# A change to a kernel

A Trainium2 kernel in Tile. Each change is traced through the code before it is run; then its result is given, and at the end why.

## The inputs

From the reference program:

~~~python
D_MODEL = 1024
BATCH = 1
SEQ = 1024
DEPTH = 1
N_MIXERS = 4
HEAD_DIM = 64
N_Q_HEADS = D_MODEL // HEAD_DIM
N_KV_HEADS = 4
GQA_GROUP = N_Q_HEADS // N_KV_HEADS
ATTN_Q_DIM = N_Q_HEADS * HEAD_DIM
ATTN_KV_DIM = N_KV_HEADS * HEAD_DIM
ATTN_IN_DIM = ATTN_Q_DIM + 2 * ATTN_KV_DIM
SWA_WINDOW = 128
SWA_BLOCK = 128
MOBA_BLOCK = 256
MOBA_TOP_K = 3
MOBA_Q_CHUNK = 64
GLA_HEADS = 4
GLA_KEY_DIM = D_MODEL // (2 * GLA_HEADS)
GLA_VAL_DIM = D_MODEL // GLA_HEADS
GLA_GATE_RANK = 16
GLA_GATE_TEMP = 16.0
GLA_IN_DIM = 2 * GLA_HEADS * GLA_KEY_DIM + 2 * GLA_HEADS * GLA_VAL_DIM + GLA_GATE_RANK
HGRN_EXPAND = 128
HGRN_HEADS = D_MODEL // HGRN_EXPAND
HGRN_KEY_DIM = HGRN_EXPAND
HGRN_VAL_DIM = D_MODEL // HGRN_HEADS
HGRN_IN_DIM = 4 * D_MODEL
LIN_CHUNK = 64
D_FF = ((8 * D_MODEL + 3 * 256 - 1) // (3 * 256)) * 256
RMS_EPS = 1e-6
kernel_name = 'hybrid_swa_moba_gla_hgrn2_trunk'
_drawn_inputs = setup_inputs
def setup_inputs(seed: int = 0) -> dict:
    key = jax.random.key(seed)
    ks = jax.random.split(key, 20)
    n_a, n_b, n_c, n_d = [(DEPTH - kind + N_MIXERS - 1) // N_MIXERS for kind in range(N_MIXERS)]
    def normal(k, shape):
        return jax.random.normal(k, shape, jnp.float32)
    def dense(k, shape, fan_in):
        return normal(k, shape) * (fan_in ** -0.5)
    def gain(k, shape):
        return 1.0 + 0.02 * normal(k, shape)
    return {
        'x': normal(ks[0], (BATCH, SEQ, D_MODEL)),
        'norm_mix': gain(ks[1], (DEPTH, D_MODEL)),
        'norm_ffn': gain(ks[2], (DEPTH, D_MODEL)),
        'swa_w_in': dense(ks[3], (n_a, D_MODEL, ATTN_IN_DIM), D_MODEL),
        'swa_sinks': 0.5 * normal(ks[4], (n_a, N_Q_HEADS)),
        'swa_w_out': dense(ks[5], (n_a, ATTN_Q_DIM, D_MODEL), ATTN_Q_DIM),
        'moba_w_in': dense(ks[6], (n_b, D_MODEL, ATTN_IN_DIM), D_MODEL),
        'moba_w_out': dense(ks[7], (n_b, ATTN_Q_DIM, D_MODEL), ATTN_Q_DIM),
        'gla_w_in': dense(ks[8], (n_c, D_MODEL, GLA_IN_DIM), D_MODEL),
        'gla_w_decay_up': dense(ks[9], (n_c, GLA_GATE_RANK, GLA_HEADS * GLA_KEY_DIM), GLA_GATE_RANK),
        'gla_b_decay': 0.1 * normal(ks[10], (n_c, GLA_HEADS * GLA_KEY_DIM)),
        'gla_out_norm': gain(ks[11], (n_c, GLA_VAL_DIM)),
        'gla_w_out': dense(ks[12], (n_c, GLA_HEADS * GLA_VAL_DIM, D_MODEL), GLA_HEADS * GLA_VAL_DIM),
        'hgrn_w_in': dense(ks[13], (n_d, D_MODEL, HGRN_IN_DIM), D_MODEL),
        'hgrn_lb_logits': 0.5 * normal(ks[14], (DEPTH, HGRN_HEADS * HGRN_KEY_DIM)),
        'hgrn_out_norm': gain(ks[15], (n_d, HGRN_VAL_DIM)),
        'hgrn_w_out': dense(ks[16], (n_d, HGRN_HEADS * HGRN_VAL_DIM, D_MODEL), HGRN_HEADS * HGRN_VAL_DIM),
        'ffn_w_gate_up': dense(ks[17], (DEPTH, D_MODEL, 2 * D_FF), D_MODEL),
        'ffn_w_down': dense(ks[18], (DEPTH, D_FF, D_MODEL), D_FF),
        'final_norm': gain(ks[19], (D_MODEL,)),
    }
def setup_inputs(seed=0):
    import zlib
    import numpy as np
    out = dict(_drawn_inputs(seed))
    spreads = {}
    factors = {'norm_mix': 5.393, 'norm_ffn': 3.905, 'final_norm': 22.731, 'swa_sinks': 33.859}
    for name, (base, spread) in spreads.items():
        noise = np.random.default_rng([zlib.crc32(name.encode()), seed]).standard_normal(out[name].shape)
        drawn = base * np.exp(spread * noise) if base else spread * noise
        out[name] = __import__('jax').numpy.asarray(drawn.astype(out[name].dtype))
    for name, factor in factors.items():
        out[name] = (out[name] * factor).astype(out[name].dtype)
    return out
~~~

## The kernel

This version passes the check below. Parts that the changes do not touch are left out, as marked.

~~~python
from contextlib import ExitStack
import numpy as np
import concourse.bass as bass
import concourse.tile as tile
from concourse import mybir
from concourse._compat import with_exitstack
from concourse.masks import make_identity
F32 = mybir.dt.float32
F32R = mybir.dt.float32r
AF = mybir.ActivationFunctionType
ALU = mybir.AluOpType
PSUM = bass.MemoryType.PSUM
DRAM = bass.MemoryType.DRAM
P = 128
T = 1024
D = 1024
NT = T // P
NK = D // P
HD = 64
NH = 16
NKV = 4
G = NH // NKV
FF = 2816
NF = FF // P
# ... lines 25 to 27 left out
def trunk_kernel(
# ... lines 29 to 37 left out
    w_dn: bass.AP,
    norm_fin: bass.AP,
    out: bass.AP,
):
# ... lines 42 to 46 left out
    w_dn = w_dn[0]
    out = out[0]
    def f(ap):
        return ap.bitcast(F32)
    def split(hi, lo, src, hi_eng, lo_eng):
        if hi_eng is nc.scalar:
            nc.scalar.activation(hi, src, AF.Copy)
        else:
            hi_eng.tensor_copy(hi, src)
        lo_eng.tensor_tensor(lo, src, f(hi), ALU.subtract)
    const = ctx.enter_context(tc.tile_pool(name="const", bufs=1))
    hpool = ctx.enter_context(tc.tile_pool(name="hpool", bufs=1))
    rows = ctx.enter_context(tc.tile_pool(name="rows", bufs=1, side="right", reuse_waits="tile"))
    wp = ctx.enter_context(tc.tile_pool(name="wp", bufs=3, side="right"))
    dram = ctx.enter_context(tc.tile_pool(name="scratch", bufs=1, space=DRAM))
    psg = ctx.enter_context(tc.tile_pool(name="psum_g", bufs=4, space=PSUM))
    psa = ctx.enter_context(tc.tile_pool(name="psum_a", bufs=4, space=PSUM))
    ident = const.tile([P, P], F32, name="ident")
    small = const.tile([P, 2 + 2 * NH + 8], F32, name="small")
    sink_bc, sink_neg = (small[:, 2 + i * NH : 2 + (i + 1) * NH] for i in range(2))
    qscale = small[:, 2 + 2 * NH :]
# ... lines 68 to 74 stand in the diff
        off = (n % 2) * P
        return HH[:, n // 2, :, p * G : (p + 1) * G, off : off + P]
    def row(name, tag):
        return rows.tile([P, D], F32, tag=tag, name=name, bufs={"xa": 4, "xb": 2, "wbc": 1}[tag])
    def stats(name):
        return rows.tile([P, 4], F32, tag="ssq", name=name, bufs=4)
    class Norm:
        def __init__(self, t, xt, w_row, key):
            self.t, self.xt, self.w_row, self.key = t, xt, w_row, key
        def scale(self, halves=False):
            key = f"{self.key}_{self.t}"
            self.xn = row(f"xn_{key}", "xb")
            ssq = stats(f"ssq_{key}")
            if halves:
                h = D // 2
                nc.scalar.activation(self.xn[:, :h], self.xt[:, :h], AF.Square, accum_out=ssq[:, 0:1])
                nc.vector.scalar_tensor_tensor(
                    self.xn[:, h:], self.xt[:, h:], 1.0, self.xt[:, h:], ALU.mult, ALU.mult, accum_out=ssq[:, 3:4]
                )
                nc.gpsimd.tensor_tensor(ssq[:, 0:1], ssq[:, 0:1], ssq[:, 3:4], ALU.add)
            else:
                nc.scalar.activation(self.xn, self.xt, AF.Square, accum_out=ssq[:, 0:1])
            nc.gpsimd.tensor_scalar(ssq[:, 1:2], ssq[:, 0:1], 1.0 / D, EPS, ALU.mult, ALU.add)
            nc.gpsimd.tensor_tensor(ssq[:, 2:3], ssq[:, 1:2], small[:, 0:1], ALU.pow)
            self.r = ssq[:, 2:3]
        def apply(self, parts=1):
            w = D // parts
            for i in range(parts):
                s = slice(i * w, i * w + w)
# ... lines 104 to 106 left out
        def transpose(self):
            self.pts = []
            for b in range(2):
                pt = psa.tile([P, 4, P], F32, tag="a", name=f"pt_{self.key}_{self.t}_{b}")
# ... lines 111 to 113 left out
                self.pts.append(pt)
        def store(self):
            slot, off = hslot(self.t)
            for b in range(2):
                hi = slot[:, 0, 4 * b : 4 * b + 4, off : off + P]
                lo = slot[:, 1, 4 * b : 4 * b + 4, off : off + P]
                split(hi, lo, self.pts[b], nc.scalar, nc.vector)
    class Weights:
        def __init__(self):
            self.jobs, self.nl, self.ns, self.lo = [], 0, 0, {}
            self.target, self.held = 0, False
        def add(self, key, shape, loader, lo_eng, alloc=None):
            alloc = alloc or (lambda shape, name: wp.tile(shape, F32R, tag="wc", name=name, bufs=3))
            self.jobs.append((key, shape, loader, lo_eng, alloc))
        def load(self, upto):
            while self.nl < min(upto, len(self.jobs)):
                key, shape, loader, _, _ = self.jobs[self.nl]
                raw = wp.tile([P] + shape, F32, tag="raw", name=f"raw_{key}", bufs=3)
                loader(raw)
                self.lo[self.nl] = raw
                self.nl += 1
        def split(self, upto):
            while self.ns < min(upto, len(self.jobs)):
                self.load(self.ns + 1)
                key, shape, _, lo_eng, alloc = self.jobs[self.ns]
                w = alloc([P, 2] + shape, f"wc_{key}")
                split(w[:, 0], w[:, 1], self.lo[self.ns], nc.scalar, lo_eng)
                self.lo[self.ns] = w
# ... lines 142 to 147 left out
        def get(self, i):
            self.split(i + 1)
            return self.lo[i]
    W = Weights()
    def cols(src, c0, cn=P):
        def go(raw):
            nc.sync.dma_start(raw, src[:, c0 : c0 + cn].rearrange("(k p) n -> p k n", p=P))
        return go
    def wo_rows(c, nh, raw):
        p, g = c // G, c % G
        for par in range(2):
            r0 = ((2 * p + par) * G + g) * HD
            nc.sync.dma_start(
                raw[par * HD : (par + 1) * HD],
                w_out[r0 : r0 + 2 * HD, nh * 512 : nh * 512 + 512].rearrange("(c d) n -> d c n", d=HD),
            )
    for half in range(2):
        for i in range(10):
            c0 = D + i * P if i < 2 else (i - 2) * P
            W.add(f"c{half}_{i}", [NK, P], cols(w_in, c0), nc.gpsimd)
    def add_wo(key, c, nh, eng, alloc=None):
        jobs[key, c // 2] = len(W.jobs)
        W.add(f"{key}_{nh}_{c}", [2, 512], lambda raw: wo_rows(c, nh, raw), eng, alloc)
    jobs = {}
    for nh in range(2):
        for c in range(0, 8, 2):
            add_wo(f"o0{nh}", c, nh, nc.gpsimd)
    for key, engs in (("oA", (nc.vector, nc.vector)), ("oB", (nc.vector, nc.gpsimd))):
        for c in range(0, 8, 2):
            for nh in range(2):
                add_wo(f"{key}{nh}", c, nh, engs[nh])
    class Stream:
        def __init__(self, gen):
            self.gen, self.late, self.done = gen, [], False
        def tick(self):
            ready = [e for e in self.late if e[0] <= 0]
            self.late = [[e[0] - 1, e[1]] for e in self.late if e[0] > 0]
            for e in ready:
                e[1]()
        def run(self, n):
            for _ in range(n):
                try:
                    delayed = next(self.gen)
                except StopIteration:
                    self.done = True
                    break
                if delayed:
                    self.late.append([6, delayed])
                self.tick()
        def finish(self):
            while not self.done:
# ... lines 199 to 202 left out
    def gemm_steps(ps, wc, half, ahead, delayed):
        hh = HH[:, 2 * half : 2 * half + 2]
        n = 0
        for k in range(NK):
            for wl, hl in ((0, 0), (0, 1), (1, 0)):
                nc.tensor.matmul(
                    ps, wc[:, wl, k], hh[:, :, hl, k, :], start=(n == 0), stop=(n == 3 * NK - 1)
# ... lines 210 to 214 left out
    vpool_cm = tc.tile_pool(name="vpool", bufs=1)
    vpool = vpool_cm.__enter__()
    VV = vpool.tile([P, NT, 2, 4, HD], F32R, name="VV")
    kpool_cm = tc.tile_pool(name="kpool", bufs=1, side="right")
    kpool = kpool_cm.__enter__()
    KH = kpool.tile([P, NKV, T], F32R, name="KH")
    KL = kpool.tile([P, NKV, T], F32R, name="KL")
    early_cm = tc.tile_pool(name="early", bufs=1)
    early = early_cm.__enter__()
    new_qst = [lambda name: early.tile([P, 2, 4, P], F32R, tag="qst", name=name, bufs=2)]
    def slope(h):
        return float(np.exp2(np.float32(-8.0 * (h + 1) / NH)))
    def qkv_steps(half):
        for i in range(10):
            ts_ = slice(half * 512, half * 512 + 512)
            j = half * 10 + i
            wc = W.get(j)
            ps = psg.tile([P, 512], F32, tag="g", name=f"pc_{half}_{i}")
            def evac(i=i, ps=ps, ts_=ts_):
                if i < 2:
                    for par in range(2):
                        r = slice(par * HD, par * HD + HD)
                        r2 = slice((1 - par) * HD, (1 - par) * HD + HD)
                        kv = 2 * i + par
                        nc.scalar.activation(KH[r, kv, ts_], ps[r], AF.Copy)
                        nc.vector.tensor_tensor(KL[r, kv, ts_], ps[r], f(KH[r, kv, ts_]), ALU.subtract)
# ... lines 241 to 243 left out
                kv, gp = (i - 2) // 2, (i - 2) % 2
                qst = new_qst[0](f"qst_{half}_{i}")
                pv = ps.rearrange("p (n q) -> p n q", n=4)
                qsc = qscale[:, i - 2 : i - 1]
                nc.scalar.activation(qst[:, 0], pv, AF.Copy, scale=qsc)
                nc.vector.scalar_tensor_tensor(qst[:, 1], pv, qsc, f(qst[:, 0]), ALU.mult, ALU.subtract)
                for gi in range(2):
                    src = f(qst[gi * HD : (gi + 1) * HD])
                    for hl in range(2):
                        row = hl if kv % 2 == 0 else 1 - hl
                        dst = q_dram[half][kv][row * HD : (row + 1) * HD, :, gp * 2 + gi]
                        nc.sync.dma_start(dst, src[:, hl])
            yield from gemm_steps(ps, wc, half, lambda j=j: W.want(j + 3), evac)
# ... lines 257 to 259 left out
    def load_x(t):
        xts[t] = row(f"x_{t}", "xa")
# ... lines 262 to 264 left out
    wv_raw = [wp.tile([P, 4, 256], F32, tag="raw", name=f"wv_raw_{i}", bufs=3) for i in range(2)]
# ... lines 266 to 292 left out
    def v_mm(t, part, order):
# ... lines 294 to 296 left out
        seq = [(0, hl, 4 * kh + k) for kh in range(2) for hl in range(2) for k in range(4)]
# ... lines 298 to 305 left out
        for par in range(2):
            nc.scalar.activation(vt[:, :, par, par, :], pv[:, :, par, :], AF.Copy)
        for par in range(2):
# ... lines 309 to 371 left out
    class Unit:
# ... lines 373 to 386 left out
        def scores(self):
            n, kv, b0, key = self.n, self.kv, self.b0, self.key
# ... lines 389 to 391 left out
            self.tt = att.tile([P, G, 2 * P], F32, tag="t", name=f"t_{key}", bufs=3)
            self.st = att.tile([P, 6, G], F32, tag="st", name=f"st_{key}", bufs=4)
            st = self.st
            for gp in range(2):
                ps = psa.tile([P, 2, 2 * P], F32, tag="a", name=f"s_{key}_{gp}")
# ... lines 397 to 407 left out
        def exps(self):
            st, b0 = self.st, self.b0
# ... lines 410 to 417 left out
        def normalise(self):
            st, b0 = self.st, self.b0
# ... lines 420 to 437 left out
        def values(self):
            self.po = psa.tile([P, G, P], F32, tag="a", name=f"po_{self.key}")
            cnt = 0
            for pr, blk in self.prs:
                for hl in range(2):
                    nc.tensor.matmul(
                        self.po,
                        VV[:, blk, self.p].rearrange("p (a b) d -> p a b d", a=2)[:, self.par],
# ... lines 446 to 450 left out
        def store_hi(self):
            slot = o_slot(self.n, self.p)
            nc.scalar.activation(slot[self.rows, 0], self.po[self.rows], AF.Copy)
        def store_lo(self):
            slot = o_slot(self.n, self.p)
            rows, orow = self.rows, self.orow
            nc.vector.tensor_tensor(slot[rows, 1], self.po[rows], f(slot[rows, 0]), ALU.subtract)
            nc.vector.tensor_tensor(slot[rows, 1], f(slot[rows, 1]), self.po[orow], ALU.add)
# ... lines 459 to 461 left out
    while not s0.done:
# ... lines 463 to 467 left out
    class Queue:
        def __init__(self):
            self.now, self.at = 0, []
        def put(self, when, step):
            self.at.append((self.now + when, len(self.at), step))
        def tick(self):
            self.now += 1
            ready = [e for e in self.at if e[0] <= self.now]
            self.at = [e for e in self.at if e[0] > self.now]
            for e in sorted(ready, key=lambda e: e[:2]):
                e[2]()
        def flush(self):
            while self.at:
                self.tick()
    def v4(ap):
        return ap.rearrange("p (k n) -> p k n", k=4)
# ... lines 484 to 488 left out
    def add_x(t, nh, ps):
        s = slice(nh * 512, nh * 512 + 512)
        nc.vector.tensor_tensor(xr[t][:, s], ps, xr[t][:, s], ALU.add)
    def square(t, nh, ps):
        s = slice(nh * 512, nh * 512 + 512)
        nc.scalar.activation(ps if t > 5 else junk, xr[t][:, s], AF.Square, accum_out=st2[t][:, nh : nh + 1])
    def store_x2(t, *halves):
        for nh in halves:
            s = slice(nh * 512, nh * 512 + 512)
            nc.sync.dma_start(x2_dram[t][:, s], xr[t][:, s])
    def rstd(t):
        st = st2[t]
        nc.gpsimd.tensor_scalar(st[:, 2:3], st[:, 0:1], 1.0 / D, EPS, ALU.mult, ALU.add)
        nc.gpsimd.tensor_scalar(st[:, 3:4], st[:, 1:2], 1.0 / D, st[:, 2:3], ALU.mult, ALU.add)
        nc.gpsimd.tensor_tensor(st[:, 2:3], st[:, 3:4], small[:, 0:1], ALU.pow)
# ... lines 504 to 507 left out
    def n_block(j, b):
        lo, up = slice(0, 512), slice(512, 1024)
        rows_, s = {"al": (0, lo), "au": (0, up), "bu": (1, up), 1: (0, lo), 3: (1, lo), 2: (1, up), 4: (0, up)}[b]
        src = t2_rows(j) if b == 2 else xn[2 * j + rows_][:, s]
        n = slice(j * P, j * P + P)
        a_, b_ = slice(0, P), slice(P, 2 * P)
        dst = {
            "al": lambda: HH[:, j, :, :4, a_], "au": lambda: HH[:, j, :, 4:, a_], "bu": lambda: HH[:, j, :, 4:, b_],
            3: lambda: HH[:, j, :, :4, b_], 1: lambda: HT[5][:, :, :, n], 2: lambda: HT[6][:, :, :, n],
            4: lambda: HT[4][:, :, :, n],
        }[b]()
        pt = psa.tile([P, 4, P], F32, tag="a", name=f"pt_b_{j}_{b}")
        for i in range(4):
            nc.tensor.transpose(pt[:, i, :], src[:, i * P : (i + 1) * P], ident)
        nc.scalar.activation(dst[:, 0], pt, AF.Copy)
        lows[j, b] = dst, pt
    lows = {}
    def n_low(j, b):
        dst, pt = lows.pop((j, b))
        nc.vector.tensor_tensor(dst[:, 1], pt, f(dst[:, 0]), ALU.subtract)
# ... lines 528 to 532 left out
    def n_sum(j, b, eng):
        xa, xb = xn[2 * j], xn[2 * j + 1]
        al, au, bl, bu, t2 = xa[:, :512], xa[:, 512:], xb[:, :512], xb[:, 512:], t2_rows(j)
        dst, p, q = {1: (al, bl, al), 3: (bl, bu, bl), 2: (t2, bu, al), 4: (au, au, t2)}[b]
        eng.tensor_tensor(dst, p, q, ALU.subtract)
    extra = {}
    def att_iter(i, stream, per):
# ... lines 540 to 544 left out
        def more(k):
            for fn in extra.get((i, k), ()):
# ... lines 547 to 552 left out
        more(0)
# ... lines 554 to 564 left out
        more(1)
# ... lines 566 to 570 left out
        more(2)
# ... lines 572 to 579 left out
    def wo_step_mm(pss, wt, half, c, nh, ci):
        p, g = c // G, c % G
        n = 0
        for i in range(4):
            o = o_slot(4 * half + i, p)
# ... lines 585 to 590 left out
    def out0_steps():
        for nh in range(2):
            pss = [psg.tile([P, 512], F32, tag="g", name=f"mo_0_{nh}_{i}") for i in range(4)]
            for c2 in range(4):
                j = 20 + nh * 4 + c2
                wt = W.get(j)
                for ci in range(2):
                    c = 2 * c2 + ci
                    for n in wo_step_mm(pss, wt, 0, c, nh, ci):
# ... lines 600 to 604 left out
                        if c == 7 and n % 3 == 0:
                            add_x(t, nh, pss[t])
                            yield lambda t=t, nh=nh, ps=pss[t]: square(t, nh, ps)
                        else:
                            yield None
        pss = [psg.tile([P, 512], F32, tag="g", name=f"mo_1_{i}") for i in range(4)]
        for c2 in range(4):
            for nh in range(2):
                j = 28 + c2 * 2 + nh
                wt = W.get(j)
                for ci in range(2):
                    c = 2 * c2 + ci
                    for i in range(2):
                        o = o_slot(4 + i, c // G)
                        ps = pss[2 * i + nh]
                        for n, (a, b) in enumerate(((0, 0), (0, 1), (1, 0))):
                            nc.tensor.matmul(
                                ps, o[:, a, c % G], wt[:, b, ci],
# ... lines 623 to 626 left out
                            if c == 7 and n == 2:
                                add_x(4 + i, nh, ps)
                                yield lambda i=i, nh=nh, ps=ps: square(4 + i, nh, ps)
                            else:
                                yield None
    raw_jobs, raws = [], {}
    class Raw:
        n = 0
        @staticmethod
        def load(upto):
            while Raw.n < min(upto, len(raw_jobs)):
                key, go = raw_jobs[Raw.n]
                raws[key] = gp.tile([P, 1024], F32, tag="raw", name="raw_" + "_".join(map(str, key)), bufs=5)
                go(raws[key])
                Raw.n += 1
        @staticmethod
        def done(key):
            raws.pop(key)
            Raw.freed += 1
            Raw.load(Raw.freed + 5)
        freed = 0
    def add_raw_gu(g, kh):
        c0 = (g % 2) * FF + (g // 2) * 2 * P
        def go(raw):
# ... lines 651 to 667 stand in the diff
        extra.setdefault((i, k), []).extend(fns)
    def load_wbc():
        nonlocal wbc
        wbc = row("wbc_ffn", "wbc")
        nc.sync.dma_start(wbc, norm_ffn[0].partition_broadcast(P))
    def swap_gp():
        nonlocal gp
        kpool_cm.__exit__(None, None, None)
        gp = ctx.enter_context(tc.tile_pool(name="gp", bufs=1, side="right", reuse_waits="tile"))
    gp = None
    ev(17, 0, load_wbc)
    for t in range(4):
        ev(24, 2, lambda t=t: store_x2(t, 0))
        ev(29, 2, lambda t=t: store_x2(t, 1))
    ev(30, 0, lambda: rstd(0), lambda: rstd(1))
    ev(30, 1, lambda: apply(0))
# ... lines 684 to 691 left out
    ev(33, 1, lambda: n_both(1, "au"), lambda: Raw.load(1))
    ev(33, 2, lambda: n_both(1, "bu"))
    for b in (1, 3, 2, 4):
        eng = nc.vector if b < 3 else nc.gpsimd
        ev(33, 1, lambda b=b, eng=eng: n_sum(0, b, eng))
        ev(34, 1, lambda b=b, eng=eng: n_sum(1, b, eng))
    ev(34, 1, lambda: Raw.load(2))
# ... lines 699 to 703 left out
    ht_cm = tc.tile_pool(name="ht", bufs=1, reuse_waits="tile")
    ht = ht_cm.__enter__()
    HT = {i: ht.tile([P, 2, 4, 512], F32R, name=f"HT{i}") for i in (6, 5, 4)}
    def moving(i, hl, k, j0, j1):
        if i in HT:
            return v4(HT[i][:, hl, k])[:, j0:j1]
        par, k0 = {1: (0, 0), 2: (0, 4), 3: (1, 4), 7: (1, 0)}[i]
        return HH[:, j0:j1, hl, k0 + k, par * P : par * P + P]
# ... lines 712 to 714 left out
    def new_ws(name):
        nonlocal ws_made, ws_pair
        m = ws_made % 9
        ws_made += 1
        if m < 3:
            return wp.tile([P, 2, 4, P], F32R, tag="raw", name=f"ws_{name}", bufs=3)
        if m % 2:
            ws_pair = wp.tile([P, 2, 2, 4, P], F32R, tag="wc", name=f"ws2_{name}", bufs=3)
            return ws_pair[:, 0]
        return ws_pair[:, 1]
    def ws_free(a):
        m = a % 9
        last = a - 9 if m < 3 or m % 2 == 0 else a - 8
        if last >= 0:
            return seq[last] in done
        return W.ns >= W_LAST - 2 + a if a < 3 else ob_done >= W_LAST - 2 + (a - 3) // 2
    order = (1, 6, 5, 7, 2, 4, 3)
    seq = [(0, 6), (0, 1), (0, 5), (0, 4), (1, 1), (1, 5), (0, 2), (0, 7), (0, 3)]
    seq += [(1, i) for i in (6, 2, 7, 4, 3)]
    head = [("h", *seq[i]) for i in range(6)] + [("l", *seq[i]) for i in range(4)]
    head += [("g", 0, 2), ("g", 0, 7), ("l", 1, 1), ("l", 1, 5), ("g", 0, 3)]
    head += [("g", 1, i) for i in (6, 2, 7, 4, 3)]
    for g in range(2, NG):
        seq += [(g, i) for i in order]
        head += [("g", g, i) for i in order]
    ws, sums, done = {}, {}, set()
    def new_sum(g, i):
        sums[g, i] = gp.tile([P, 4, P], F32, tag="sum", name=f"sum_{g}_{i}", bufs=4)
        return sums[g, i]
    def prep(item):
        steps = []
        g, i = item
        name = f"{g}_{i}"
        lk, hk = ("g", g, 0), ("g", g, 1)
        def blk(r, j):
            return v4(raws[lk if r == 0 else hk])[:, :, j * P : j * P + P]
        def tt(i, a, b, op):
            def go():
                x, y = a(), b()
                nc.gpsimd.tensor_tensor(new_sum(g, i), x, y, op)
            made.add((g, i))
            steps.append(go)
        if i in (5, 6) and (g, 1) not in made:
            tt(1, lambda: blk(0, 1), lambda: blk(1, 1), ALU.add)
        if i == 6:
            tt(2, lambda: sums[g, 1], lambda: blk(0, 0), ALU.subtract)
        elif i == 7:
            tt(3, lambda: blk(0, 0), lambda: blk(0, 1), ALU.subtract)
        elif i == 3:
            tt(4, lambda: blk(1, 0), lambda: sums[g, 2], ALU.subtract)
        src = {
# ... lines 766 to 768 left out
        def hi():
            ws[item] = w = new_ws(name)
            nc.scalar.activation(w[:, 0], src(), AF.Copy)
        def lo():
            w = ws[item]
            nc.vector.tensor_tensor(w[:, 1], src(), f(w[:, 0]), ALU.subtract)
            if i == 7:
                Raw.done(lk)
            if i == 3:
                Raw.done(hk)
        return steps + [hi, lo]
    made = set()
    nprep = 0
    def prep_more(n, spread):
        nonlocal nprep
        while n and nprep < len(seq) and ws_free(nprep):
            steps = prep(seq[nprep])
            for i, st in enumerate(steps):
                Q.put(1 + i * spread // len(steps), st)
            nprep += 1
            n -= 1
    Q = Queue()
    banks, p1s, us, gates, ups = {}, {}, {}, {}, {}
    def act_tile(g, f_):
        kp, u = g // 2, g % 2
        store = ups if u else gates
        if (kp, f_) not in store:
            store[kp, f_] = row(f"{'up' if u else 'gate'}_{kp}_{f_}", "xb" if u else "xa")
        return store[kp, f_]
    def finish(g, f_, half, ps=None):
        kp, u = g // 2, g % 2
        s = slice(half * 512, half * 512 + 512)
        gate = gates[kp, f_] if u else act_tile(g, f_)
        if u == 0:
            nc.scalar.activation(gate[:, s], gate[:, s] if ps is None else ps, AF.Silu)
            return
        if ps is None:
            nc.gpsimd.tensor_tensor(gate[:, s], gate[:, s], ups[kp, f_][:, s], ALU.mult)
# ... lines 807 to 815 stand in the diff
            nc.scalar.activation(p1s[g], banks[g, "A"], AF.Copy)
        def u(n):
            if n == 0:
                us[g] = row(f"u_{g}", "wbc")
            nc.vector.tensor_tensor(us[g][:, n * 512 : n * 512 + 512], banks[g, "B"], p1s[g], ALU.add)
        def c(bank, n, f_, half):
            dst = act_tile(g, f_)[:, half * 512 : half * 512 + 512]
            nc.vector.tensor_tensor(dst, banks[g, bank], us[g][:, n * 512 : n * 512 + 512], ALU.add)
        if i == 1:
            Q.put(4, p1)
            if g == 0:
                Q.put(6, lambda: u(0))
        elif i == 6:
            if g:
                Q.put(4, lambda: u(0))
        elif i == 7:
            Q.put(4, lambda: u(1))
            Q.put(8, lambda: c("C", 1, 1, 1))
            Q.put(12, lambda: finish(g, 1, 1))
            if g == 0:
                Q.put(13, lambda: c("D", 1, 1, 0))
                Q.put(16, lambda: finish(g, 1, 0))
        elif i == 2:
            Q.put(6, lambda: finish(g, 0, 0, banks[g, "A"]))
        elif i == 4:
            if g:
                Q.put(4, lambda: c("D", 1, 1, 0))
                Q.put(8, lambda: finish(g, 1, 0))
        elif i == 3:
            Q.put(4, lambda: c("C", 0, 0, 1))
            Q.put(8, lambda: finish(g, 0, 1))
    BANK = {1: ("A", psg, "g"), 2: ("A", psg, "g"), 6: ("B", psa, "a"), 7: ("B", psa, "a"),
            5: ("C", psg, "g"), 3: ("C", psg, "g"), 4: ("D", psa, "a")}
    def product(part, g, i):
        letter, pool, tag = BANK[i]
        first = i not in (2, 7, 3)
        if first and part != "l":
            banks[g, letter] = pool.tile([P, 512], F32, tag=tag, name=f"gu_{g}_{letter}")
        ps, w = banks[g, letter], ws[g, i]
        j0, j1 = {"g": (0, 4), "h": (0, 3), "l": (3, 4)}[part]
        n = 0
        for k in range(4):
            for wl, hl in ((0, 0), (0, 1), (1, 0)):
                nc.tensor.matmul(
                    v4(ps)[:, j0:j1], w[:, wl, k], moving(i, hl, k, j0, j1),
                    start=(first and part != "l" and n == 0), stop=(n == 11), skip_group_check=True,
                )
                n += 1
                Q.tick()
    opss = [psg.tile([P, 512], F32, tag="g", name=f"mo_2_{i}") for i in range(4)]
    def o_mm(i, c, nh, wt):
        o = o_slot(6 + i, c // G)
        for n, (a, b) in enumerate(((0, 0), (0, 1), (1, 0))):
# ... lines 869 to 872 left out
            Q.tick()
    def o_products():
        nonlocal ob_done
        for c2 in range(3):
            for nh in range(2):
                j = 36 + 2 * c2 + nh
                wt = W.get(j)
# ... lines 880 to 886 left out
        wts = [W.get(42), W.get(43)]
# ... lines 888 to 893 left out
    def at(when, fn, *a):
        Q.put(when, lambda: fn(*a))
# ... lines 896 to 906 left out
    at(24, Raw.load, 3)
    at(44, Raw.load, 4)
    at(64, Raw.load, 5)
# ... lines 910 to 913 left out
    for i, nh, w in ((0, 0, 80), (0, 1, 86), (1, 0, 92), (1, 1, 98)):
        at(w, add_x, 6 + i, nh, opss[2 * i + nh])
        at(w + 2, square, 6 + i, nh, opss[2 * i + nh])
    at(89, rstd, 6)
    at(101, rstd, 7)
    at(100, store_x2, 6, 0, 1)
    at(110, store_x2, 7, 0, 1)
    at(99, apply, 6)
    at(106, apply, 7)
    at(108, n_both, 3, "al")
    at(111, n_both, 3, "au")
    at(119, n_sum, 3, 1, nc.vector)
    at(120, n_block, 3, "bu")
    at(121, n_sum, 3, 3, nc.gpsimd)
    at(121, n_sum, 3, 2, nc.vector)
    at(122, n_low, 3, "bu")
# ... lines 930 to 961 stand in the diff
            prep_more(2, 11)
        product(*item)
# ... lines 964 to 981 stand in the diff
            fin[t] = stats(f"ssq_f_{t}"), row(f"sq_{t}", "xb")
        st, y = fin[t]
        a = acc[t]
        if t < NT - 1:
            if nh == 1:
                nc.scalar.activation(y, a, AF.Square, accum_out=st[:, 0:1])
                nc.gpsimd.tensor_scalar(st[:, 3:4], st[:, 0:1], 1.0 / D, EPS, ALU.mult, ALU.add)
                nc.gpsimd.tensor_tensor(st[:, 2:3], st[:, 3:4], small[:, 0:1], ALU.pow)
                if t > 0:
                    final_store(t - 1)
            return
        s = slice(nh * 512, nh * 512 + 512)
        nc.scalar.activation(row(f"junk_{nh}", "xa")[:, :512], a[:, s], AF.Square, accum_out=st[:, nh : nh + 1])
        if nh == 0:
            nc.gpsimd.tensor_scalar(st[:, 2:3], st[:, 0:1], 1.0 / D, EPS, ALU.mult, ALU.add)
            final_store(t - 1)
        nc.vector.tensor_tensor(y[:, s], a[:, s], wbc[:, s], ALU.mult)
        if nh == 0:
            return
        nc.gpsimd.tensor_scalar(st[:, 3:4], st[:, 1:2], 1.0 / D, st[:, 2:3], ALU.mult, ALU.add)
        nc.gpsimd.tensor_tensor(st[:, 2:3], st[:, 3:4], small[:, 0:1], ALU.pow)
        nc.vector.tensor_scalar(y[:, :512], y[:, :512], st[:, 2:3], None, ALU.mult)
        nc.sync.dma_start(out[t * P : (t + 1) * P, :512], y[:, :512])
        nc.scalar.activation(y[:, 512:], y[:, 512:], AF.Copy, scale=st[:, 2:3])
        nc.scalar.dma_start(out[t * P : (t + 1) * P, 512:], y[:, 512:])
    def final_store(t):
# ... lines 1008 to 1046 stand in the diff
    "x", "norm_mix", "norm_ffn", "swa_w_in", "swa_sinks", "swa_w_out", "ffn_w_gate_up", "ffn_w_down", "final_norm",
]
_OUTS = [((1, 1024, 1024), "float32")]
def kernel(**inputs):
    import numpy as _np
    import concourse.bacc as _bacc
    import concourse.tile as _tile
    from concourse import mybir as _mybir
    from concourse.bass_utils import run_bass_kernel_spmd as _run
    nc = _bacc.Bacc("TRN2", target_bir_lowering=False, num_devices=1)
    arrays, args = {}, []
    for name in _INS:
        a = _np.ascontiguousarray(inputs[name])
        arrays[f"in_{name}_dram"] = a
        args.append(nc.dram_tensor(f"in_{name}_dram", a.shape, _mybir.dt.from_np(a.dtype), kind="ExternalInput").ap())
    for i, (shape, dtype) in enumerate(_OUTS):
        dt = _mybir.dt.from_np(_np.dtype(dtype))
        args.append(nc.dram_tensor(f"out_{i}_dram", shape, dt, kind="ExternalOutput").ap())
# ... lines 1065 to 1068 left out
~~~

## The check

Each version is built for the chip and then run in the instruction-level simulator with its race detector on. The run must end, and the outputs must be finite and agree with the reference within bounds. A version can fail by a data race, a semaphore race, a deadlock, NaN or inf, wrong values, a read of memory that it has not written, or a refusal by the build. The simulator fills memory that was never written with NaN and refuses most reads of bytes that still belong to an earlier tile. Tile gives a tile its slot at its first write; tiles of one tag take their slots in the order in which the code first writes them, while other ready work may be reordered; a deadlock over slots is found when the kernel is built.

## Change 1, to the kernel above

~~~diff
--- before.py
+++ after.py
@@ -68,7 +68,10 @@
     HH = hpool.tile([P, 4, 2, NK, 2 * P], F32R, name="HH")
     q_dram = [[dram.tile([P, 4, G, P], F32, name=f"qs_{i}_{kv}") for kv in range(NKV)] for i in range(2)]
     x2_dram = [dram.tile([P, D], F32, name=f"x2s_{t}") for t in range(NT)]
-    act_dram = [dram.tile([P, T], F32, name=f"act_{c}") for c in range(NF)]
+    DROUNDS = (2, 2, 2, 3)
+    NPAIR = sum(DROUNDS)
+    actp_dram = [[dram.tile([P, T], F32, name=f"actp_{p}_{b}") for b in range(4)] for p in range(NPAIR)]
+    act_dram = {c: dram.tile([P, T], F32, name=f"act_{c}") for c in range(2 * NPAIR, NF)}
     def hslot(t):
         return HH[:, t // 2], (t % 2) * P
     def o_slot(n, p):
@@ -651,17 +654,21 @@
             src = w_gu[kh * 512 : kh * 512 + 512, c0 : c0 + 2 * P]
             nc.sync.dma_start(raw.rearrange("p (k n) -> p k n", k=4), src.rearrange("(k p) n -> p k n", p=P))
         raw_jobs.append((("g", g, kh), go))
-    def add_raw_act(c):
-        raw_jobs.append((("a", c), lambda raw: nc.sync.dma_start(raw, act_dram[c])))
-    def add_raw_dn(c):
-        raw_jobs.append((("d", c), lambda raw: nc.sync.dma_start(raw, w_dn[c * P : (c + 1) * P, :])))
+    def add_raw_act(key, src):
+        raw_jobs.append((key, lambda raw: nc.sync.dma_start(raw, src)))
     NG = NF
     for g in range(NG):
         add_raw_gu(g, 0)
         add_raw_gu(g, 1)
-    for c in range(NF):
-        add_raw_act(c)
-        add_raw_dn(c)
+    drounds = []
+    for n in DROUNDS:
+        at_ = drounds[-1][-1] + 1 if drounds else 0
+        drounds.append(range(at_, at_ + n))
+        for b in range(4):
+            for p in drounds[-1]:
+                add_raw_act(("s", p, b), actp_dram[p][b])
+    for c in act_dram:
+        add_raw_act(("a", c), act_dram[c])
     s2 = Stream(out0_steps())
     wbc = None
     def ev(i, k, *fns):
@@ -807,9 +814,30 @@
         else:
             nc.vector.tensor_tensor(gate[:, s], gate[:, s], ps, ALU.mult)
         acts[kp, f_] = acts.get((kp, f_), 0) + 1
-        if acts[kp, f_] == 2:
-            nc.sync.dma_start(act_dram[2 * kp + f_], gate)
+        if kp >= NPAIR:
+            if acts[kp, f_] == 2:
+                nc.sync.dma_start(act_dram[2 * kp + f_], gate)
+        elif acts[kp, f_] == 2 and acts.get((kp, 1 - f_), 0) == 2:
+            act_sums(kp)
     acts = {}
+    def act_sums(kp):
+        a, b = slice(0, 512), slice(512, 1024)
+        g0, g1, u0, u1 = gates[kp, 0], gates[kp, 1], ups[kp, 0], ups[kp, 1]
+        for i, (dst, x_, y_, op) in enumerate((
+            (u1[:, a], g0[:, b], g1[:, b], ALU.add),
+            (u0[:, b], g0[:, a], g0[:, b], ALU.subtract),
+            (u0[:, a], u1[:, a], g0[:, a], ALU.subtract),
+            (u1[:, b], g1[:, a], u0[:, a], ALU.subtract),
+        )):
+            Q.put(2 + 5 * i, lambda dst=dst, x_=x_, y_=y_, op=op: nc.gpsimd.tensor_tensor(dst, x_, y_, op))
+        def store():
+            rows_ = actp_dram[kp]
+            nc.sync.dma_start(rows_[0][:, a], g0[:, a])
+            nc.sync.dma_start(rows_[0][:, b], g1[:, a])
+            nc.sync.dma_start(rows_[3][:, a], g1[:, b])
+            nc.sync.dma_start(rows_[1], u0)
+            nc.sync.dma_start(rows_[2], u1)
+        Q.put(30, store)
     def after(g, i):
         def p1():
             p1s[g] = gp.tile([P, 512], F32, tag="p1", name=f"p1_{g}", bufs=1)
@@ -930,32 +958,111 @@
     at(123, n_sum, 3, 4, nc.vector)
     for b, w in ((1, 126), (2, 131), (3, 136), (4, 141)):
         at(w, n_both, 3, b)
-    slots = {}
-    def h_slot(par, k0):
-        return [HH[:, j, :, k0 : k0 + 4, par * P : par * P + P] for j in range(4)]
-    slots[1], slots[2], slots[4], slots[5] = h_slot(0, 0), h_slot(0, 4), h_slot(1, 0), h_slot(1, 4)
-    def d_steps(c, j):
-        key = ("a" if j < 2 else "d", c)
-        def src():
-            return v4(raws[key][:, (j % 2) * 512 : (j % 2) * 512 + 512])
+    slots = [HH[:, j, :, k0 : k0 + 4, par * P : par * P + P] for par, k0 in ((0, 0), (1, 0), (0, 4), (1, 4)) for j in range(4)]
+    DORDER = (1, 2, 6, 7, 5, 3, 4)
+    LAST4 = list(act_dram)
+    dops, d_slot, d_left = [], {}, {}
+    for ps_ in drounds:
+        for i in DORDER:
+            for p in ps_:
+                dops += [("s", i, p), ("w", i, p)]
+    for c in LAST4:
+        dops += [("c", c, 0), ("c", c, 2)]
+    dops += [("c", c, 3) for c in LAST4] + [("c", c, 1) for c in LAST4]
+    for o, op in enumerate(dops):
+        d_slot[op] = slots[o % 16]
+    d_done, ndop = set(), 0
+    w_raw, w_closed, w_next, w_pair = {}, set(), 0, None
+    G_OPS = len(seq)
+    def w_free(a):
+        m = a % 9
+        olds = (a - 9,) if m < 3 else (a - 9, a - 8) if m % 2 else ()
+        return all(seq[o] in done if o < G_OPS else o - G_OPS in w_closed for o in olds)
+    def w_more():
+        nonlocal w_next, w_pair
+        while w_next < NF and w_free(G_OPS + w_next):
+            c, m = w_next, (G_OPS + w_next) % 9
+            if m < 3:
+                raw = wp.tile([P, 1024], F32, tag="raw", name=f"wd_{c}", bufs=3)
+            elif m % 2:
+                w_pair = wp.tile([P, 2, 1024], F32, tag="wc", name=f"wd2_{c}", bufs=3)
+                raw = w_pair[:, 0]
+            else:
+                raw = w_pair[:, 1]
+            nc.sync.dma_start(raw, w_dn[c * P : (c + 1) * P, :])
+            w_raw[c] = raw
+            w_next += 1
+    t2_raw = {}
+    def d_steps(op):
+        kind, i, p = op
+        dst = d_slot[op]
+        steps, eng, end = [], nc.vector, None
+        if kind == "c":
+            half = slice((p % 2) * 512, (p % 2) * 512 + 512)
+            if p < 2:
+                key = ("a", i)
+                if key not in raws:
+                    return None
+                src = lambda: raws[key][:, half]
+                end = (lambda: Raw.done(key)) if p == 1 else None
+            else:
+                if i not in w_raw:
+                    return None
+                src = lambda: w_raw[i][:, half]
+                end = (lambda: w_closed.add(i)) if p == 3 else None
+        elif kind == "s":
+            b, h = {1: (0, 0), 2: (0, 1), 6: (1, 0), 7: (1, 1), 5: (2, 0), 3: (2, 1), 4: (3, 0)}[i]
+            key = ("s", p, b)
+            if key not in raws:
+                return None
+            src = lambda: raws[key][:, h * 512 : h * 512 + 512]
+            end = (lambda: Raw.done(key)) if h or b == 3 else None
+            eng = nc.gpsimd
+        else:
+            c0, c1 = 2 * p, 2 * p + 1
+            if c0 not in w_raw or c1 not in w_raw:
+                return None
+            b11, b12 = w_raw[c0][:, :512], w_raw[c0][:, 512:]
+            b21, b22 = w_raw[c1][:, :512], w_raw[c1][:, 512:]
+            def tt(dst, x_, y_):
+                return lambda: nc.gpsimd.tensor_tensor(dst, x_, y_, ALU.subtract)
+            def t2():
+                t2_raw[p] = gp.tile([P, 512], F32, tag="sum", name=f"t2_{p}", bufs=4)
+                nc.gpsimd.tensor_tensor(t2_raw[p], b22, b11, ALU.subtract)
+            if i == 6:
+                steps = [tt(b11, b12, b11), t2]
+            elif i == 7:
+                steps = [tt(b12, b22, b12)]
+            elif i == 4:
+                steps = [lambda: tt(b21, b21, t2_raw[p])()]
+            src = {
+                1: lambda: b11, 2: lambda: b21, 6: lambda: t2_raw[p], 7: lambda: b12, 5: lambda: b11,
+                3: lambda: b22, 4: lambda: b21,
+            }[i]
+            end = {5: lambda: w_closed.add(c0), 4: lambda: w_closed.add(c1)}.get(i)
         def hi():
-            if c in (0, 3):
-                slots.setdefault(c % 7, []).append(new_ws(f"d_{c}_{j}"))
-            nc.scalar.activation(slots[c % 7][j][:, 0], src(), AF.Copy)
+            nc.scalar.activation(dst[:, 0], v4(src()), AF.Copy)
         def lo():
-            w = slots[c % 7][j]
-            nc.vector.tensor_tensor(w[:, 1], src(), f(w[:, 0]), ALU.subtract)
-            if j % 2:
-                Raw.done(key)
-        return [hi, lo]
-    D_FIRST = {
-        6: ((0, 0),), 5: ((0, 1), (1, 0)), 4: ((0, 2), (1, 1)), 3: ((0, 3), (1, 2)), 2: ((1, 3), (2, 0)),
-        1: ((2, 1), (2, 2)), 0: ((2, 3),),
-    }
-    def d_prep(left):
-        for c, j in D_FIRST[left]:
-            for i, st in enumerate(d_steps(c, j)):
-                Q.put(1 + 3 * i, st)
+            eng.tensor_tensor(dst[:, 1], v4(src()), f(dst[:, 0]), ALU.subtract)
+            if end:
+                end()
+                w_more()
+        return steps + [hi, lo]
+    def d_more(n, spread):
+        nonlocal ndop
+        todo = []
+        while n and ndop < len(dops):
+            o = ndop
+            free = (NG - 1, (1, 7, 2, 3)[o // 4]) in done if o < 16 else dops[o - 16][1:] in d_done
+            steps = d_steps(dops[o]) if free else None
+            if steps is None:
+                break
+            todo.append(steps)
+            ndop += 1
+            n -= 1
+        total = sum(len(st) for st in todo)
+        for k, st in enumerate(st for steps in todo for st in steps):
+            Q.put(1 + k * spread // total, st)
     o_products()
     for n, item in enumerate(head):
         if Q.now >= 96 + 48:
@@ -964,18 +1071,51 @@
         if item[0] != "h":
             done.add(item[1:])
             after(*item[1:])
-        left = len(head) - 1 - n
-        if left < 7:
-            d_prep(left)
+        if len(head) - 1 - n < 7:
+            w_more()
+            d_more(2, 10)
     Q.flush()
     ht_cm.__exit__(None, None, None)
     accp = ctx.enter_context(tc.tile_pool(name="accp", bufs=1, reuse_waits="tile"))
     acc = [accp.tile([P, D], F32, name=f"acc_{t}") for t in range(NT)]
-    slots[6] = [accp.tile([P, 2, 4, P], F32R, name=f"dx_{i}") for i in range(4)]
+    y1 = [accp.tile([P, 512], F32, name=f"y1_{j}") for j in range(4)]
+    y7 = [accp.tile([P, 512], F32, name=f"y7_{j}") for j in range(4)]
     wbc = row("wbc_fin", "wbc")
-    for t in range(NT):
+    for t in (0, 2, 4, 6, 1, 3, 5, 7):
         nc.sync.dma_start(acc[t], x2_dram[t])
     nc.sync.dma_start(wbc, norm_fin.partition_broadcast(P))
+    def d_out(i, j):
+        a, b = slice(0, 512), slice(512, 1024)
+        return {
+            1: y1[j], 2: acc[2 * j][:, a], 6: acc[2 * j][:, b], 7: y7[j], 5: acc[2 * j + 1][:, b],
+            3: acc[2 * j][:, b], 4: acc[2 * j + 1][:, a],
+        }[i]
+    dbanks = {}
+    def d_product(r, i):
+        ps_ = drounds[r]
+        first = i in (1, 6, 5, 4)
+        bank = "X" if i in (1, 2, 5, 3) else "Y"
+        for j in range(4):
+            if first:
+                pool, tag = (psg, "g") if bank == "X" else (psa, "a")
+                dbanks[bank, j] = pool.tile([P, 512], F32, tag=tag, name=f"d_{r}_{i}_{j}")
+            ps = dbanks[bank, j]
+            n = 0
+            for p in ps_:
+                a_, d_ = d_slot["s", i, p], d_slot["w", i, p]
+                for a, b in ((0, 0), (0, 1), (1, 0)):
+                    nc.tensor.matmul(
+                        v4(ps), a_[:, a, j], d_[:, b], start=(first and n == 0), stop=(n == 3 * len(ps_) - 1),
+                        skip_group_check=True,
+                    )
+                    n += 1
+                    Q.tick()
+            def out_(ps=ps, dst=d_out(i, j)):
+                if r == 0 and i in (1, 7):
+                    nc.scalar.activation(dst, ps, AF.Copy)
+                else:
+                    nc.vector.tensor_tensor(dst, ps, dst, ALU.add)
+            Q.put(3, out_)
     fin = {}
     def final_norm(t, nh):
         if nh == 0:
@@ -1008,39 +1148,48 @@
         nc.vector.tensor_tensor(acc[t], acc[t], wbc, ALU.mult)
         nc.scalar.activation(acc[t], acc[t], AF.Copy, scale=fin[t][0][:, 2:3])
         nc.sync.dma_start(out[t * P : (t + 1) * P, :], acc[t])
-    ROUNDS = (3, 3, 4, 3, 3, 3, 3)
-    c0 = 0
-    for r, size in enumerate(ROUNDS):
-        cs = range(c0, c0 + size)
-        c0 += size
-        if r + 1 < len(ROUNDS):
-            more = [st for c in range(c0, c0 + ROUNDS[r + 1]) for j in range(4) for st in d_steps(c, j)]
-            for i, st in enumerate(more):
-                Q.put(1 + i * (48 * size - 8) // len(more), st)
-        for t in range(NT):
-            for nh in range(2):
-                pool, tag = (psg, "g") if nh else (psa, "a")
-                ps = pool.tile([P, 512], F32, tag=tag, name=f"d_{r}_{t}_{nh}")
-                s = slice(nh * 512, nh * 512 + 512)
-                n = 0
-                for c in cs:
-                    sl = slots[c % 7]
-                    a_, d_ = sl[t % 2], sl[2 + nh]
-                    for a, b in ((0, 0), (0, 1), (1, 0)):
-                        nc.tensor.matmul(
-                            v4(ps), a_[:, a, t // 2], d_[:, b],
-                            start=(n == 0), stop=(n == 3 * size - 1),
-                        )
-                        n += 1
-                        Q.tick()
-                def add(r=r, t=t, nh=nh, s=s, ps=ps):
-                    nc.vector.tensor_tensor(acc[t][:, s], ps, acc[t][:, s], ALU.add)
-                    if r == len(ROUNDS) - 1:
-                        final_norm(t, nh)
-                if t == NT - 1 and r == len(ROUNDS) - 1:
-                    add()
-                else:
-                    Q.put(4, add)
+    for r, ps_ in enumerate(drounds):
+        for i in DORDER:
+            w_more()
+            d_more(2 * len(ps_) + 1, 12 * len(ps_) - 3)
+            d_product(r, i)
+            for p in ps_:
+                d_done.add((i, p))
+    def y_sums(j):
+        a, b = slice(0, 512), slice(512, 1024)
+        lo, up = acc[2 * j], acc[2 * j + 1]
+        return [
+            lambda dst=dst, x_=x_: nc.gpsimd.tensor_tensor(dst, dst, x_, ALU.add)
+            for dst, x_ in ((lo[:, b], y1[j]), (y7[j], y1[j]), (up[:, a], y7[j]), (up[:, b], y7[j]))
+        ]
+    for j in range(4):
+        for k, st in enumerate(y_sums(j)):
+            Q.put(6 + 22 * j + 5 * k, st)
+    while ndop < len(dops):
+        w_more()
+        before = ndop
+        d_more(16, 4)
+        Q.tick()
+        assert ndop > before
+    for t in range(NT):
+        for nh in range(2):
+            pool, tag = (psg, "g") if nh else (psa, "a")
+            ps = pool.tile([P, 512], F32, tag=tag, name=f"dl_{t}_{nh}")
+            s = slice(nh * 512, nh * 512 + 512)
+            n = 0
+            for c in LAST4:
+                a_, d_ = d_slot["c", c, t % 2], d_slot["c", c, 2 + nh]
+                for a, b in ((0, 0), (0, 1), (1, 0)):
+                    nc.tensor.matmul(v4(ps), a_[:, a, t // 2], d_[:, b], start=(n == 0), stop=(n == 11))
+                    n += 1
+                    Q.tick()
+            def add(t=t, nh=nh, s=s, ps=ps):
+                nc.vector.tensor_tensor(acc[t][:, s], ps, acc[t][:, s], ALU.add)
+                final_norm(t, nh)
+            if t == NT - 1:
+                add()
+            else:
+                Q.put(4, add)
     Q.flush()
     manual.__exit__(None, None, None)
 _INS = [
~~~

### Trace

1. Hunks in diff order.
- DRAM: `actp_dram[p][b]`, 9 pairs x 4 tiles of [128, 1024]; `act_dram` becomes a dict with keys 18 to 21.
- Raw jobs: after 44 gate/up jobs come `("s", p, b)` by round, then `("a", c)`.
- `finish`: for kp < 9, `act_sums(kp)` forms sums in the `ups` tiles (tag xb) and stores them.
- `slots`: 16 HH views; `dops`, `d_slot`, the `w_free` ring over tags raw and wc, `d_steps`, `d_more`.
- Head loop: calls `w_more` and `d_more(2, 10)` in its last seven trips.
- `accp`: `dx` is replaced by `y1` and `y7`; `d_product` uses banks X (psg) and Y (psa).
- Tail: four rounds of seven products, `y_sums`, then the plain products for channels 18 to 21.

2. Is the algebra right? With A11=g0a, A21=g0b, A12=g1a, A22=g1b, the stores hold S1=A21+A22 in u1a, S3=A11-A21 in u0b, S2=S1-A11 in u0a and S4=A12-S2 in u1b. The weights give T1=b12-b11, T2=b22-T1, T3=b22-b12, and op 4 gives b21-T2, a negated T4. Bank X holds P1, then P1+P2 into lo/a; later P5 into up/b, then P5+P3 into lo/b. Bank Y holds P6 into lo/b, then P6+P7 into y7; later the negated P4 goes into up/a. `y_sums` adds y1 to lo/b and to y7, then y7 to up/a and up/b. All four quadrants match Winograd's form.

3. Are the in-place weight changes early? `tt(b11, b12, b11)` is a step of op 6, emitted after the hi and lo of op 1. b12 is overwritten at 7, after 6 read it; b21 at 4, after 2. c0 closes at 5 and c1 at 4, their last uses. The order holds because each `d_more` spread ends inside the product that follows it (10 of 12 ticks, 21 of 24, 33 of 36) or, after the last head item, in `Q.flush()`.

4. Can a product run before its slot is written? In the head, `(21, (1,7,2,3)[o//4])` gates the slots. After items 1, 6, 5, 7, 2, 4, 3, `ndop` is 2, 4, 4, 6, 8, 10, 12 if raws are present. Round 0 product 0 needs ops 0 to 3. Before product m the count becomes 16+4m, of which 12+4m were emitted earlier, against a need of 4m+4. In the three-pair round (base 84), 94+6m emitted is weighed against 90+6m. For first use the map 1:(0,0), 7:(1,0), 2:(0,4), 3:(1,4) agrees with the `slots` order. Slots are reused only after `dops[o - 16][1:] in d_done`.

5. Weight ring: `len(seq)` is 9+5+20*7 = 154, and 154 % 9 = 1. Channels 0 and 1 take raw and 2 to 7 take pairs; channel 8 has m=0 and waits for seq[153]. Channel 9 waits for channel 0 closed, 11 for 2 and 3, 17 for 8. Channel 17 is first needed at op 89, whose slot already needs op 73, the one closing channel 8. Channel 20 needs 11 and 12; 12 closes at op 109, before op 131. No circular wait appears. `t2_raw` holds at most three live tiles of tag sum's four.

6. Activation raws: five buffers, `Raw.load(Raw.freed + 5)`. Round 0 needs jobs 44 and 45 first; prep of g=21 frees the last gate/up raws. In the last round, local job 4 needs no frees within the round, job 5 needs one, and job 8 needs four (supplied by op 7's lo steps). The four `("a", c)` tiles fit five buffers.

7. `act_sums` lifetimes: puts at 2, 7, 12, 17 and the store at 30. One g lasts 84 ticks. The next `ups` are first written during g+2, and gates have four xa slots, so neither forces an early overwrite. u0[:, :512], which `c` never writes, is filled by S2 before `rows_[1]` is stored from u0. That read is covered.

8. Does each DRAM tile get fully written before its load? `rows_[0]` gets [:, a] and [:, b]; `rows_[1]` gets all of u0; `rows_[2]` all of u1. `rows_[3]` gets only `nc.sync.dma_start(rows_[3][:, a], g1[:, b])`. No printed line writes columns 512 to 1023 of `actp_dram[kp][3]`.

9. What does the load read? The job is `add_raw_act(("s", p, b), actp_dram[p][b])` for every b in range(4), and it runs `nc.sync.dma_start(raw, src)` with raw [P, 1024]. So for b=3 it reads all 1024 columns: 128 x 512 fp32 words (256 KiB) never written, for each of nine pairs. The first is job 50 (p=0, b=3). No schedule avoids it. Does anything later consume the bytes? For i=4, h is 0, so only [:, :512] is split; the second half of raw goes unused. The output therefore stays finite. The rule, however, counts the read itself.

10. PSUM: each [128, 512] fp32 tile is one bank. The `start` flag is set only for i in (1, 6, 5, 4), the first product of each bank tile. The Trainium skill's PSUM page says a matmul without `first_mm` accumulates where the bit is set, so P2 adds to P1. The evacuation of i=1 is emitted three ticks after each j's product, before i=2 reaches that j, and Tile orders same-bank accesses. The GpSimd operands added are all SBUF, as that page requires.

11. Space: `dx` was 4 x 4 KiB; y1 plus y7 is 8 x 2 KiB, the same 16 KiB.

12. Tail: c ops number 126 to 141, and each waits on an s/w op at most numbered 125. After the last round every remaining op is free with its raws present, so `assert ndop > before` holds. (c,3) is emitted within four ticks and first read at tick 12; (c,1) at 24. `y_sums` for j=0 ends at tick 21, and row tile 1's first add in the tail comes at about 40.

13. Weighing: algebra, slots, rings and banks close. The remaining fault is certain on every schedule: the load of `("s", p, 3)` reads a DRAM half that nobody writes. The forecast is a refusal for reading unwritten memory; a pass is possible only if a DMA copy of unused bytes goes unchecked.

Verdict before the run: it reads memory that it has not written, or goes out of bounds (chance of passing: 34 in 100).

### Result

The version produced NaN or inf.

~~~text
NonfiniteError: actp_0_3_97 has 65536 nan elements, 50%
~~~

## Trying a fix

Steps 8 and 9 found this fault. `actp_0_3_97` is pair 0, b=3; 65536 NaN elements are 128 x 512, 50% of [P, T]. The repair makes the tile and its load as wide as the one stored quarter, for all nine pairs, since op 4 needs only 512 columns.

~~~diff
--- before.py
+++ after.py
@@ -71,5 +71,5 @@
     DROUNDS = (2, 2, 2, 3)
     NPAIR = sum(DROUNDS)
-    actp_dram = [[dram.tile([P, T], F32, name=f"actp_{p}_{b}") for b in range(4)] for p in range(NPAIR)]
+    actp_dram = [[dram.tile([P, T if b < 3 else 512], F32, name=f"actp_{p}_{b}") for b in range(4)] for p in range(NPAIR)]
     act_dram = {c: dram.tile([P, T], F32, name=f"act_{c}") for c in range(2 * NPAIR, NF)}
     def hslot(t):
@@ -656,5 +656,6 @@
         raw_jobs.append((("g", g, kh), go))
     def add_raw_act(key, src):
-        raw_jobs.append((key, lambda raw: nc.sync.dma_start(raw, src)))
+        w = 512 if key[0] == "s" and key[2] == 3 else T
+        raw_jobs.append((key, lambda raw: nc.sync.dma_start(raw[:, :w], src)))
     NG = NF
     for g in range(NG):
@@ -835,5 +836,5 @@
             nc.sync.dma_start(rows_[0][:, a], g0[:, a])
             nc.sync.dma_start(rows_[0][:, b], g1[:, a])
-            nc.sync.dma_start(rows_[3][:, a], g1[:, b])
+            nc.sync.dma_start(rows_[3], g1[:, b])
             nc.sync.dma_start(rows_[1], u0)
             nc.sync.dma_start(rows_[2], u1)
~~~

Each `actp_{p}_3` now has 512 columns, all stored from `g1[:, b]` and all loaded into `raw[:, :512]`. For i=4, h is 0, so `src` reads only those columns; the raw's other half is neither filled nor read. Job counts, raw buffers and SBUF space stay the same, and DRAM use shrinks. The remaining risk is a second fault that the NaN hid, in the order of the slot refills or in the numerical bounds of the down-projection sums; the recounted algebra and lifetimes make a pass likelier. Chance of passing: 77 in 100.

The patched version passed the check.

The run confirms the narrowed tile, store and load: the check passes with the quarter products, weight ring and tail all in place; the patched version was not run on a chip. The patch cures the mismatch for all nine pairs, adds no ordering and gives up no part of the change. The tile's new width and the load's were tested together, so this run does not show which of them the check requires. No other printed place needs the same mend.

## Why change 1 failed

By the check's own statement, never-written memory holds NaN, and a read of memory that the version has not written fails it. The load of each `actp_{p}_3` is such a read, though no instruction later uses the copied bytes. The message names the tile and reports its unwritten half as NaN elements.

Before the change each `act_dram` tile was stored whole from `gate` and loaded whole, so its width on the two sides could not differ. `act_sums` gives `rows_[3]` a single quarter but kept the common shape.

On a chip the stray half would do no harm: product 4 alone uses b = 3, and the rest of the raw tile is never read.

The trace in hindsight. The cause was reached, but the kind of failure forecast was not. Steps 8 and 9 decided it.

Step 13's "a refusal for reading unwritten memory" is false: the message is a NonfiniteError on NaN elements.

Step 4's "94+6m emitted" is false for m = 0: the round before leaves 56+16+24 = 96; from m = 1 it holds.

Step 6's "job 8 needs four (supplied by op 7's lo steps)" is false: op 2 frees three tiles and op 7 the fourth.

The result settles the doubt in step 13: the version fails although nothing uses the copied bytes. The patched version's pass shows no further fault in the algebra, slots and rings.

To carry over. When a change packs results into scratch DRAM tiles of one common shape, compare the columns each tile's stores write with the columns its load reads. Under a simulator that fills unwritten memory with NaN, a copy of a half nobody later uses can still fail the check.
